# A change to a kernel

A Trainium2 kernel in Tile. Each change is traced through the code before it is run; then its result is given, and at the end why.

## The inputs

From the reference program:

~~~python
D_MODEL = 2048
BATCH = 1
SEQ = 256
DEPTH = 1
D_MIX = D_MODEL
SSD_WIDTH = D_MIX // 2
ATT_WIDTH = D_MIX - SSD_WIDTH
SSD_HEAD_DIM = 64
SSD_HEADS = SSD_WIDTH // SSD_HEAD_DIM
SSD_GROUPS = 2
SSD_STATE = 128
SSD_CHUNK = 128
CONV_WIDTH = 4
CONV_CH = SSD_WIDTH + 2 * SSD_GROUPS * SSD_STATE
ATT_HEAD_DIM = 64
ATT_HEADS = ATT_WIDTH // ATT_HEAD_DIM
ATT_KV_HEADS = 4
ATT_GROUP = ATT_HEADS // ATT_KV_HEADS
KV_WIDTH = ATT_KV_HEADS * ATT_HEAD_DIM
CMP_BLOCK = 32
CMP_STRIDE = 16
CMP_HIDDEN = 256
SEL_BLOCK = 64
N_SELECT = 16
WINDOW = 512
Q_BLOCK = 128
N_BRANCH = 3
ROPE_THETA = 500000.0
ROPE_DIM = ATT_HEAD_DIM // 4
D_FF = -((-8 * D_MODEL) // (3 * 256)) * 256
NORM_EPS = 1e-6
NEG_INF = -1e30
FORCE_SCORE = 1e4
IN_WIDTHS = (SSD_WIDTH, CONV_CH, SSD_HEADS, ATT_WIDTH, KV_WIDTH, KV_WIDTH, KV_WIDTH, KV_WIDTH, KV_WIDTH, KV_WIDTH, ATT_HEADS * N_BRANCH)
D_IN = sum(IN_WIDTHS)
D_MIX_2 = D_MODEL
D_FOX = D_MIX_2 // 2
D_HGRN = D_MIX_2 - D_FOX
FOX_HEADS = 8
def setup_inputs(seed=0):
    out = dict(first_inputs(seed))
    for name, value in second_inputs(seed + 1).items():
        if name != "x":
            out[name + "_2"] = value
    return out
def setup_inputs(seed=0):
    import zlib
    import numpy as np
    out = dict(_drawn_inputs(seed))
    spreads = {}
    factors = {'conv_b': 2.723,
     'cmp_pe_k': 8.0,
     'g_mix_pre_2': 2.698,
     'g_hgrn_out_2': 34.892,
     'g_mix_post_2': 32.732,
     'g_ffn_pre_2': 41.439,
     'conv_b_2': 40.329,
     'g_ffn_post_2': 187.303,
     'g_ple_in_2': 189.705,
     'g_ple_post_2': 200.0}
    for name, (base, spread) in spreads.items():
        noise = np.random.default_rng([zlib.crc32(name.encode()), seed]).standard_normal(out[name].shape)
        drawn = base * np.exp(spread * noise) if base else spread * noise
        out[name] = jnp.asarray(drawn.astype(out[name].dtype))
    for name, factor in factors.items():
        out[name] = (out[name] * factor).astype(out[name].dtype)
    return out
~~~

## The kernel

This version passes the check below. Parts that the changes do not touch are left out, as marked.

~~~python
from contextlib import ExitStack
import numpy as np
import concourse.bass as bass
import concourse.tile as tile
from concourse import mybir
F32 = mybir.dt.float32
F32R = mybir.dt.float32r
U32 = mybir.dt.uint32
AF = mybir.ActivationFunctionType
OP = mybir.AluOpType
AX = mybir.AxisListType
T = 256
D = 2048
KD = D // 128
FF = 5632
NF = FF // 128
EPS = 1e-6
NEG = -1e30
HEADS = 16
# ... lines 20 to 27 stand in the diff
def _columns(table, spec):
    at = 0
    for name, n in spec:
        table[name] = (at, at + n)
        at += n
    return at
N_PAR = _columns(PAR, [
# ... lines 35 to 41 stand in the diff
    ("ident", 128), ("tri", 128), ("ones", 128), ("after", 128), ("cos", 16), ("sin", 16),
    ("causal", 256), ("cmp_bias", 30), ("cmp_keep", 30), ("diag8", 8), ("hg", 768),
])
def constants():
    c = np.zeros((128, N_CST), np.float32)
    def put(name, a):
        lo, hi = CST[name]
        c[:len(a), lo:hi] = np.asarray(a, np.float32).reshape(len(a), hi - lo)
    i = np.arange(128)
# ... lines 51 to 71 left out
    put("hg", hg)
    return c
class Net:
    def __init__(self, ctx, tc, a, out):
        self.tc, self.nc, self.a, self.out = tc, tc.nc, a, out
        self.fix = ctx.enter_context(tc.tile_pool(name="fix", bufs=1))
# ... lines 78 to 86 stand in the diff
        return (eng or self.nc.vector).tensor_tensor(out, x, y, op=op)
    def stt(self, out, x, s, y, op0, op1, **kw):
        return self.nc.vector.scalar_tensor_tensor(out, x, s, y, op0=op0, op1=op1, **kw)
    def ts(self, out, x, s1, s2, op0, op1=None, eng=None):
        kw = {} if op1 is None else {"op1": op1}
        return (eng or self.nc.vector).tensor_scalar(out, x, s1, s2, op0=op0, **kw)
    def mm(self, out, l, r, start=True, stop=True):
        return self.nc.tensor.matmul(out, l, r, start=start, stop=stop, skip_group_check=True)
    def slot(self, shape, name, dt=F32, tag="keep"):
        return self.big.tile(shape, dt, name=name, tag=tag, bufs=SLOTS[tag][0])
    def small(self, shape, name):
        return self.wk.tile(shape, F32, name=name, tag="m1", bufs=6)
    def bank(self, shape, name="m", tag="a"):
        return self.mp.tile(shape, F32, name=name, tag=tag, bufs=BANKS[tag])
    def reserve(self, t):
# ... lines 102 to 108 stand in the diff
    def cst(self, name, rows=128):
        lo, hi = CST[name]
        return self.cst_t[:rows, lo:hi]
    def operand(self, n, name, tag="keep"):
        per = SLOTS[tag][1] // 2
        tiles = [self.slot([128, per, 2, T], f"{name}{i}", F32R, tag) for i in range(-(-n // per))]
        return [tiles[k // per][:, k % per] for k in range(n)]
    def hidden(self, name):
        return self.operand(28, name) + self.operand(16, name + "w", "work")
    def split(self, xs, k, x, gain=None):
        t = xs[k]
        if gain is None:
            self.act(t[:, 0], x)
            self.tt(t[:, 1], x, t[:, 0].bitcast(F32), OP.subtract)
        else:
            self.act(t[:, 0], x, scale=gain)
            self.stt(t[:, 1], x, gain, t[:, 0].bitcast(F32), OP.mult, OP.subtract)
    def weights(self, src, n):
        nc = self.nc
        raw = self.ring.tile([128, RING], F32, name="raw", tag="raw", bufs=4)
        hi = self.ring.tile([128, RING], F32R, name="hi", tag="hi")
        lo = self.ring.tile([128, RING], F32R, name="lo", tag="lo")
# ... lines 131 to 137 left out
    def lin_b(self, src, ft, ks, xs, step):
        ps = self.st.tile([128, 2, T], F32, name="psb", tag="st")
        k0, last = ks[0], ks[-1]
        for at in range(k0, last + 1, step):
            n = min(step, last + 1 - at)
            with self.urgent():
                hi, lo = self.weights(src[ft, :, at:at + n, :], n * 128)
# ... lines 145 to 150 left out
    def lead_b(self, src, n, xs, feed=None):
        ps = [self.st.tile([128, 2, T], F32, name=f"psl{f}", tag="st") for f in range(n)]
        for at in range(0, KD, 2):
            if feed:
                feed(at)
            with self.urgent():
                hi, lo = self.weights(src[:n, :, at:at + 2, :].rearrange("f p k c -> p f (k c)"), n * 256)
# ... lines 158 to 164 left out
    def joined(self, ps):
        c = self.wk.tile([128, T], F32, name="jc", tag="jc")
        self.act(c, ps[:, 1])
        m = self.wk.tile([128, T], F32, name="jm", tag="jm")
        self.tt(m, ps[:, 0], c, OP.add)
        return m
    def lin_a(self, src, c, w, xs, step, ps=None):
        if ps is None:
            ps = [self.st.tile([128, 512], F32, name=f"psa{i}", tag="st") for i in range(2)]
        for at in range(0, len(xs), step):
# ... lines 175 to 185 stand in the diff
                    self.mm(p, xh, l, start=False, stop=False)
                    self.mm(p, xl, h, start=False, stop=k == len(xs) - 1)
        return ps
    def scaled(self, out, ps, r):
        self.turn ^= 1
        if self.turn:
            self.act(out, ps, scale=r)
        else:
            self.ts(out, ps, r, None, OP.mult)
    def chunk(self, src, c, w, xs, step, r, dst):
        ps = self.lin_a(src, c, w, xs, step)
        lo, hi = c * w, (c + 1) * w
        with self.urgent():
            for b, e, t, at in dst:
                x, y = max(lo, b), min(hi, e)
                if x < y:
                    for i in range(2):
                        self.scaled(t[:, i, at + x - b:at + y - b], ps[i][:, x - lo:y - lo], r[:, i:i + 1])
    def sum_squares(self, acc, k, x, scale=1.0):
        if k == 0:
            self.act(acc, x, AF.Square, scale=scale)
        else:
            sq = self.wk.tile([128, T], F32, name="sq", tag="sq", bufs=2)
            self.act(sq, x, AF.Square, scale=scale)
# ... lines 210 to 216 stand in the diff
        if n > 16:
            self.act(r, m, AF.Ln)
            self.act(r, r, AF.Exp, scale=-0.5)
        else:
            self.tt(r, m, self.mhalf[:, :n], OP.pow, self.nc.gpsimd)
        self.tt(q, r, r, OP.mult)
        self.stt(q, q, -0.5, m, OP.mult, OP.mult)
        self.stt(r, q, 1.5, r, OP.add, OP.mult)
        return r
    def across(self, acc, name, tag):
        p = self.bank([128, T], name, tag) if tag else self.st.tile([128, T], F32, name=name, tag="st")
        self.mm(p, self.cst("ones"), acc)
# ... lines 229 to 236 stand in the diff
            self.mm(p[:, i:i + 1], rb[:1, i * 128:(i + 1) * 128], self.cst("ones", 1)[:, :1])
        r = self.fix.tile([128, 2], F32, name=name, tag="rcol", bufs=2)
        self.nc.vector.tensor_copy(r, p)
        return r
    def flip(self, out, x):
        self.nc.tensor.transpose(out, x, self.cst("ident")[:x.shape[0], :x.shape[0]])
    def moved(self, out, ps):
        self.turn ^= 1
        if self.turn:
            self.act(out, ps)
        else:
            self.nc.vector.tensor_copy(out, ps)
    def load(self):
        nc = self.nc
        self.par_t = self.fix.tile([128, N_PAR], F32, name="par")
        self.cst_t = self.fix.tile([128, N_CST], F32, name="cst")
        self.h = self.fix.tile([128, KD, T], F32, name="h")
        self.mhalf = self.fix.tile([128, 16], F32, name="mhalf")
        nc.vector.memset(self.mhalf, -0.5)
        with self.urgent():
            nc.sync.dma_start(self.par_t[:, :16], self.a["par"][:, :16])
    def first_operand(self):
        self.acc = self.fix.tile([128, T], F32, name="acc0", tag="acc", bufs=2)
        self.xs = self.operand(KD, "xs", "operand")
        def feed(k):
            nc = self.nc
# ... lines 263 to 270 stand in the diff
        return feed
    def feature_tile(self, out, src, ft, xs, rb):
        ps = self.lin_b(src, ft, range(KD), xs, 8)
        with self.urgent():
            self.tt(out, self.joined(ps), rb, OP.mult)
    def cmp_columns(self):
        self.kc = self.slot([128, 4, T], "kc")
        for ft in range(4):
            self.feature_tile(self.kc[:, ft], self.a["w_cmp"], ft, self.xs, self.rb)
# ... lines 280 to 291 stand in the diff
        nc, a = self.nc, self.a
        g = []
        for v in range(2):
            pe = self.par("pe_v" if v else "pe_k").rearrange("p (a k) -> p a k", a=2)
            g0 = self.slot([128, 2, 2, 16, 16], f"g0{v}", tag="work")
            nc.gpsimd.memset(g0[:, :, :, N_CMP:], 0.0)
            for f in range(2):
                src = self.kc[:, 2 * v + f]
                for par in range(2):
# ... lines 301 to 311 left out
        for at in range(0, 16, 4):
# ... lines 313 to 335 left out
    def cmp_tables(self):
        nc = self.nc
        hid, w2 = self.compressed()
        p = self.bank([128, 4, 16], "kcmp")
        for k in range(2):
            self.mm(p.rearrange("p g i -> p (g i)"), w2[:, 0, k].rearrange("p a d -> p (a d)"), hid[:, k, :64],
                    start=k == 0, stop=k == 1)
        self.kb = self.fix.tile([128, 4, 2, 15], F32, name="kb")
        nc.gpsimd.memset(self.kb, 0.0)
        for s in range(2):
            nc.vector.tensor_copy(self.kb[s * 64:(s + 1) * 64, :, s], p[s * 64:(s + 1) * 64, :, :N_CMP])
        self.vb = []
        hv = hid[:, :, 64:].rearrange("p k (g i) -> p k g i", g=4)
        for half in range(2):
            p = self.bank([120, 64], "vcmp")
            hh = self.small([128, 2, 2, 4, 15], "hh")
            for k in range(2):
                nc.vector.tensor_copy(hh[:, k], hv[:, k, 2 * half:2 * half + 2, None, :N_CMP].to_broadcast([128, 2, 4, 15]))
            for k in range(2):
                self.mm(p, hh[:, k].rearrange("p g j i -> p (g j i)"), w2[:, 1, k, 0], start=k == 0, stop=k == 1)
            v = self.small([120, 64], "vc")
            nc.vector.tensor_copy(v, p)
            vb = self.misc[:120, 512 * half:512 * half + 512].rearrange("p (h d) -> p h d", h=8)
            self.tt(vb, v[:, None, :].to_broadcast([120, 8, 64]),
                    self.cst("diag8", 120)[:, :, None].to_broadcast([120, 8, 64]), OP.mult)
            self.vb.append(vb)
# ... lines 362 to 368 left out
    def rope(self, dst, src, n, tag):
        c = self.cst("cos").rearrange("p (a d) -> p a d", a=2)[:, :, None, :].to_broadcast([128, 2, n, 8])
        s = self.cst("sin").rearrange("p (a d) -> p a d", a=2)[:, :, None, :].to_broadcast([128, 2, n, 8])
        t = [self.small([128, 2, 16, 8], f"rp{i}")[:, :, :n] for i in range(4)]
        x1, x2 = src[:, :, :, 0:8], src[:, :, :, 8:16]
        self.tt(t[0], x1, c, OP.mult)
        self.tt(t[1], x2, s, OP.mult)
        self.tt(t[2], x2, c, OP.mult)
        self.tt(t[3], x1, s, OP.mult)
        for d in dst:
            self.tt(d[:, :, :, 0:8], t[0], t[1], OP.subtract)
            self.tt(d[:, :, :, 8:16], t[2], t[3], OP.add)
    def flipped_pairs(self, src, name):
        out = self.slot([128, 8, T], name)
        for j in range(0, 8, 2):
            p = self.bank([128, 2, 2, 128], "fl", "b")
            for q in range(2):
                for i in range(2):
# ... lines 387 to 408 stand in the diff
        for i in range(2):
            p = self.bank([128, 16, 15], "cs")
            for j in range(8):
                self.mm(p[:, 2 * j:2 * j + 2], qu[:, j, i * 128:(i + 1) * 128], self.kb[:, j // 2])
            s = self.small([128, 16, 15], "cmps")
            mx = self.small([128, 16], "cmpm")
            bias = self.cst("cmp_bias").rearrange("p (a i) -> p a i", a=2)[:, i, None, :].to_broadcast([128, 16, 15])
            keep = self.cst("cmp_keep").rearrange("p (a i) -> p a i", a=2)[:, i, None, :].to_broadcast([128, 16, 15])
            self.tt(s, p, bias, OP.add)
            nc.vector.tensor_reduce(mx, s, axis=AX.X, op=OP.max)
            self.tt(s, s, mx[:, :, None].to_broadcast([128, 16, 15]), OP.subtract)
            self.act(s, s, AF.Exp, scale=0.125)
            nc.vector.tensor_reduce(mx, s, axis=AX.X, op=OP.add)
            nc.vector.reciprocal(mx, mx)
            self.tt(mx, mx, self.gate[:, i, :, 0], OP.mult)
            self.tt(s, s, keep, OP.mult)
            self.tt(s, s, mx[:, :, None].to_broadcast([128, 16, 15]), OP.mult)
            pt = self.bank([120, 2, 128], "cpt", "b")
            for half in range(2):
                self.flip(pt[:, half], s[:, 8 * half:8 * half + 8].rearrange("p h i -> p (h i)"))
            t = self.misc[:120, 1024 + 256 * i:1280 + 256 * i].rearrange("p (a t) -> p a t", a=2)
            self.moved(t, pt)
            self.pc.append(t)
# ... lines 432 to 435 left out
    def nsa_group(self, g, i, ma):
# ... lines 437 to 442 left out
        for q in range(2):
            scores = self.slot([128, 2, 2, T], "ns", tag="work")
            st = self.small([128, 2, 2, 2], "nst")
            for j in range(2):
# ... lines 447 to 450 left out
                for r in range(2):
                    x, lo, s = scores[:, j, r, :n], st[:, 0, j, r:r + 1], st[:, 1, j, r:r + 1]
# ... lines 453 to 479 left out
    def to_operand(self, xs, k0, src, gain=None):
        for j in range(0, 8, 2):
            p = self.bank([128, 2, 2, 128], "fl", "b")
            for q in range(2):
                for i in range(2):
                    self.flip(p[:, q, i], src[:, i, (j + q) * 128:(j + q + 1) * 128])
            for q in range(2):
                x = p[:, q].rearrange("p a b -> p (a b)")
                self.split(xs, k0 + j + q, x, None if gain is None else gain[:, j + q:j + q + 1])
    def ssd_columns(self):
        a = self.a
        cw = self.par("conv_w").rearrange("p (f j) -> p f j", j=4)
        cb = self.par("conv_b")
        self.xc = self.slot([128, 8, T], "xc")
        self.bc = self.slot([128, 4, T], "bc", tag="work")
        feed = self.first_operand()
        lead = self.lead_b(a["w_xbc"], 3, self.xs, feed)
        for ft in range(12):
            u = self.wk.tile([128, T], F32, name="cu", tag="cv", bufs=3)
            if ft < 3:
                with self.urgent():
                    m = self.joined(lead[ft])
                    if ft == 0:
                        self.rb = self.norm(self.acc, "n0", "c")
                        self.r = self.columns(self.rb, "r0", "c")
                    self.tt(u, m, self.rb, OP.mult)
            else:
                self.feature_tile(u, a["w_xbc"], ft, self.xs, self.rb)
            y = self.xc[:, ft] if ft < 8 else self.bc[:, ft - 8]
            with self.urgent():
                self.act(y, u, AF.Identity, scale=cw[:, ft, 3:4], bias=cb[:, ft:ft + 1])
                for s in range(1, 4):
                    self.stt(y[:, s:], u[:, :T - s], cw[:, ft, 3 - s:4 - s], y[:, s:], OP.mult, OP.add)
            if ft % 4 == 3:
# ... lines 514 to 523 stand in the diff
        def row(name):
            return self.par(name)[:, None, :].to_broadcast(n)
        x, e, q, s2 = (self.small(n, f"dt_{s}") for s in "xeqs")
        self.dt = self.fix.tile(n, F32, name="dt")
        self.tt(x, self.ug[:, :, 48:64], row("dt_bias"), OP.add)
        self.stt(e, x, -1.0, x, OP.mult, OP.min)
        self.act(e, e, AF.Exp)
        self.ts(q, e, 2.0, None, OP.add)
# ... lines 532 to 538 left out
        self.ts(x, x, 0.0, None, OP.max)
        self.stt(self.dt, q, 2.0, x, OP.mult, OP.add)
        al = self.fix.tile([128, 16], F32, name="al")
        self.act(al, self.par("a_log"), AF.Exp)
        self.adt = self.fix.tile(n, F32, name="adt")
        self.stt(self.adt, self.dt, -1.0, al[:, None, :].to_broadcast(n), OP.mult, OP.mult)
        p = self.bank([128, 3, 16], "ac")
        for c in range(2):
            self.mm(p[:, c], self.cst("tri"), self.adt[:, c])
# ... lines 548 to 556 stand in the diff
            for f in range(0, 8, 4):
# ... lines 558 to 564 stand in the diff
        for g in range(2):
            self.flip(p[:, g], self.bc[:, g, :128])
        self.misc2 = self.slot([128, 2048], "misc2")
        bt = self.misc2[:, 512:768].rearrange("p (g s) -> p g s", g=2)
# ... lines 569 to 575 stand in the diff
            self.mm(p, bt[:, g], xd[:, 8 * g:8 * g + 8].rearrange("p h d -> p (h d)"))
            self.moved(st[:, g], p)
        self.state = st
        p = self.bank([128, 2, 2, 128], "cb")
        for g in range(2):
            for c in range(2):
                s = slice(c * 128, (c + 1) * 128)
                self.mm(p[:, g, c], self.bc[:, g, s], self.bc[:, 2 + g, s])
        self.cbm = self.misc2[:, :512].rearrange("p (g s) -> p g s", g=4)
# ... lines 585 to 630 stand in the diff
        self.tt(h, h, ps[:, 1], OP.add)
    def ffn_hidden(self, gate, up):
        self.act(gate, gate, AF.Silu)
        v = self.wk.tile([128, T], F32, name="hv", tag="hv")
        self.tt(v, gate, up, OP.mult)
        return v
    def block1(self):
        a = self.a
        self.load()
        self.ssd_columns()
        self.att_columns([0])
        self.ssd_steps()
        self.ssd_tokens()
# ... lines 644 to 665 stand in the diff
            with self.urgent():
                self.add_to_h(ft, ps)
# ... lines 668 to 673 stand in the diff
                if ft == 0:
                    rb = self.norm(acc, "n1", "c")
                g = self.joined(pg)
                self.tt(g, g, rb, OP.mult)
                self.act(g, g, AF.Silu)
            pu = self.lin_b(a["w_up"], ft, range(KD), xs, 8)
            with self.urgent():
                u = self.joined(pu)
                self.tt(u, u, rb, OP.mult)
# ... lines 683 to 685 left out
    def between(self, hs):
# ... lines 687 to 689 left out
        acc = self.fix.tile([128, T], F32, name="acc2", tag="acc", bufs=2)
        acc_w = self.fix.tile([128, T], F32, name="acc3", tag="acc", bufs=2)
        self.xs = self.operand(KD, "x2", "operand")
        for ft in range(KD):
# ... lines 694 to 722 left out
    def hgrn_head(self, h, f, q):
# ... lines 724 to 730 left out
        self.act(t, t, AF.Ln, bias=1.0)
# ... lines 732 to 769 left out
        st = w[:, :2].rearrange("p a b -> p (a b)")[:, :384].rearrange("p (c t) -> p c t", c=3)
# ... lines 771 to 814 left out
    def fox(self, ms):
# ... lines 816 to 824 left out
        self.act(t, t, AF.Ln, bias=1.0)
        self.stt(uf, uf, 0.0, t, OP.min, OP.subtract)
        scale = 128.0 ** -0.5
        self.ts(uf, uf, -(128.0 ** 0.5), None, OP.mult)
        lo, hi = CST["tri"][0], CST["ones"][1]
        tri2, tri = self.cst_t[:, lo:hi], self.cst("tri")
        mask = self.cst("causal")
        for h in range(8):
# ... lines 833 to 844 left out
            st = self.small([128, 2, 2], "fst")
            for c, (b, e, m) in enumerate(((0, 128, mask[:, 128:]), (128, 384, mask))):
                nc.vector.tensor_tensor_reduce(p[:, b:e], ps[:, b:e], m, op0=OP.add, op1=OP.min, scale=-scale,
                                               scalar=3e38, accum_out=st[:, 0, c:c + 1])
                self.act(p[:, b:e], p[:, b:e], AF.Exp, scale=-1.0, bias=st[:, 0, c:c + 1],
                         accum_out=st[:, 1, c:c + 1])
            nc.vector.reciprocal(st[:, 1], st[:, 1])
            for c, (b, e) in enumerate(((0, 128), (128, 384))):
                self.ts(p[:, b:e], p[:, b:e], st[:, 1, c:c + 1], None, OP.mult)
            pt = self.bank([128, 3, 128], "fpt", "b")
            for c in range(3):
                self.flip(pt[:, c], p[:, 128 * c:128 * c + 128])
            t = w[:, :384]
            self.moved(t, pt.rearrange("p a b -> p (a b)"))
            o = self.bank([128, T], "fo", "c")
            v = self.fv[:, :, 128 * h:128 * h + 128]
            self.mm(o, v[:, 0], t[:, :256], stop=False)
            self.mm(o[:, 128:], v[:, 1], t[:, 256:], start=False)
            self.split(ms, h, o)
    def add_normed(self, y, acc, name, xs, gain, acc2):
        rb = self.norm(acc, name)
        for k in range(KD):
            t = self.wk.tile([128, T], F32, name="jm", tag="jm")
            h = self.h[:, k]
            self.tt(t, y[k], rb, OP.mult)
            self.tt(h, h, t, OP.add)
            self.split(xs, k, h, gain[:, k:k + 1])
            self.sum_squares(acc2, k, h)
    def wide(self, name, tag="keep"):
        t = [self.slot([128, 8, T], f"{name}{i}", tag=tag) for i in range(2)]
        return [x[:, k] for x in t for k in range(8)]
    def column(self, name):
        return self.fix.tile([128, T], F32, name=name, tag="acc", bufs=2)
    def project(self, pr, c, tags):
        ps = [self.bank([128, 512], f"pj{c}{i}", t) for i, t in enumerate(tags)]
        return self.lin_a(self.a["w_proj"], c, 512, pr, 2, ps)
    def mixed(self):
        a = self.a
        self.hgrn()
        ms = self.operand(8, "mf")
# ... lines 885 to 889 left out
        ms = ms + self.operand(8, "mh")
        self.to_operand(ms, 8, self.ob)
        for ft in range(KD):
# ... lines 893 to 896 left out
        acc = self.column("acc4")
        for ft in range(KD):
# ... lines 899 to 905 left out
    def ffn2(self, mix, acc):
        a = self.a
        xs, acc2 = self.operand(KD, "xg", "operand"), self.column("acc5")
        with self.urgent():
            self.add_normed(mix, acc, "n4", xs, self.par("ffn_pre"), acc2)
        cw = self.par("conv_w2").rearrange("p (f j) -> p f j", j=3)
        cb = self.par("conv_b2")
        hs = self.hidden("hg")
        rb, gate = None, None
        lead = self.lead_b(a["w_up2"], 3, xs)
        for n in range(2 * NF):
            ft = n // 2 + NF * (n % 2)
            ps = lead[n] if n < len(lead) else self.lin_b(a["w_up2"], n, range(KD), xs, 8)
            with self.urgent():
                if rb is None:
                    rb = self.norm(acc2, "n5")
                u = self.joined(ps)
                self.tt(u, u, rb, OP.mult)
                y = self.wk.tile([128, T], F32, name="cv", tag="cv", bufs=3)
                self.act(y, u, AF.Identity, scale=cw[:, ft, 2:3], bias=cb[:, ft:ft + 1])
                for s in (1, 2):
                    self.stt(y[:, s:], u[:, :T - s], cw[:, ft, 2 - s:3 - s], y[:, s:], OP.mult, OP.add)
                if n % 2 == 0:
                    self.act(y, y, AF.Silu)
# ... lines 930 to 934 left out
        acc = self.column("acc6")
        for ft in range(KD):
# ... lines 937 to 943 left out
    def block2(self):
        a, nc = self.a, self.nc
        mix, acc = self.mixed()
# ... lines 947 to 952 left out
        ff, acc = self.ffn2(mix, acc)
# ... lines 954 to 963 left out
        xs, acc2 = self.operand(KD, "xp"), self.column("acc7")
        with self.urgent():
            self.add_normed(ff, acc, "n6", xs, self.par("ple_in"), acc2)
        rows = self.slot([128, 2048], "rows")
        nc.scalar.dma_start(rows, a["row"])
        ss = self.fix.tile([128, 2, 4], F32, name="ess")
        eg = [self.slot([128, 2, 1024], f"eg{i}") for i in range(1)] + [late]
        r = None
        ht = []
        for c in range(4):
            ps = self.lin_a(a["w_pg"], c, 512, xs, 2)
            with self.urgent():
                if r is None:
                    r = self.columns(self.norm(acc2, "n7"), "r7")
                for i in range(2):
                    g = self.slot([128, 512], "sig", tag="work")
                    self.act(g, ps[i], AF.Sigmoid, scale=r[:, i:i + 1])
                    e = eg[c // 2][:, i, 512 * (c % 2):512 * (c % 2) + 512]
                    self.tt(e, g, early[c][i] if c < 2 else e, OP.mult)
                    self.act(g, e, AF.Square, accum_out=ss[:, i, c:c + 1])
                    self.tt(e, e, rows[:, 512 * c:512 * c + 512], OP.mult, nc.gpsimd)
            if c < 2:
                t = self.slot([128, 2, 1024], f"ht{c}", tag="operand" if c else "keep")
                ht.append(t)
# ... lines 988 to 994 left out
        with self.urgent():
            nc.vector.tensor_reduce(s, ss, axis=AX.X, op=OP.add)
            r = self.rsqrt(s, 2, "n8r", 1.0 / D)
            for c in range(4):
                for i in range(2):
                    at = slice(512 * (c % 2), 512 * (c % 2) + 512)
# ... lines 1001 to 1011 left out
def tiles_b(w, cols):
    w = w[:, cols]
    k, n = w.shape
    return np.ascontiguousarray(w.reshape(k // 128, 128, n // 128, 128).transpose(2, 1, 0, 3))
def tiles_a(w, width):
    k, n = w.shape
    return np.ascontiguousarray(w.reshape(k // 128, 128, n // width, width).transpose(2, 1, 0, 3))
def by_feature(v):
    return np.asarray(v).reshape(-1, 128).T
def layout(i):
    i = {k: np.asarray(v) for k, v in i.items()}
    p = np.zeros((128, N_PAR), np.float32)
    def put(name, v):
        lo, hi = PAR[name]
        p[:, lo:hi] = v
    for name, key in (("attn", "attn_norm_w"), ("ffn", "ffn_norm_w"), ("final", "final_norm_w"),
                      ("mix_pre", "g_mix_pre_2"), ("mix_post", "g_mix_post_2"), ("ffn_pre", "g_ffn_pre_2"),
                      ("ffn_post", "g_ffn_post_2"), ("ple_in", "g_ple_in_2"),
                      ("conv_b", "conv_b"), ("ssd_norm", "ssd_norm_w"), ("conv_b2", "conv_b_2")):
        put(name, by_feature(i[key]))
    put("conv_w", i["conv_w"][0].reshape(4, 12, 128).transpose(2, 1, 0).reshape(128, 48))
    put("conv_w2", i["conv_w_2"][0].reshape(3, 88, 128).transpose(2, 1, 0).reshape(128, 264))
# ... lines 1034 to 1050 stand in the diff
    d["cmp_w2"] = np.ascontiguousarray(np.broadcast_to(w2, (2, 128, 2, 2, 64)))
    for key in ("w_out", "w_gate", "w_up", "w_down"):
        d[key] = tiles_b(i[key][0], slice(None))
    w = i["w_in_2"][0]
    d["w_fq"], d["w_fk"] = tiles_b(w, slice(0, 1024)), tiles_b(w, slice(1024, 2048))
    d["w_fv"] = tiles_a(w[:, 2048:3080], 344)
    d["w_hq"], d["w_hf"] = tiles_b(w, slice(3080, 4104)), tiles_b(w, slice(4104, 5128))
    d["w_hi"], d["w_hg"] = tiles_a(w[:, 5128:6152], 512), tiles_a(w[:, 6152:], 512)
# ... lines 1059 to 1077 left out
~~~

## The check

Each version is built for the chip and then run in the instruction-level simulator with its race detector on. The run must end, and the outputs must be finite and agree with the reference within bounds. A version can fail by a data race, a semaphore race, a deadlock, NaN or inf, wrong values, a read of memory that it has not written, or a refusal by the build. The simulator fills memory that was never written with NaN and refuses most reads of bytes that still belong to an earlier tile. Tile gives a tile its slot at its first write; tiles of one tag take their slots in the order in which the code first writes them, while other ready work may be reordered; a deadlock over slots is found when the kernel is built. The race detector takes semaphore waits and drains, with what follows from them, as order. Queue order serves between TensorE's matmuls and transposes, except in the row-tile case below; on another engine it does not order a compute instruction's write after an earlier compute instruction's read, whatever the distance. It also counts as data races, when nothing orders them, two engines on one PSUM bank and 32-partition quadrant, reads included; two matmuls from different row tiles of one tiling mode into one bank and quadrant; and two Pool instructions in which different Q7 cores both read or both write the same 16 partitions, the cores being counted from each operand's start partition. A wait on an engine's compute instruction covers its earlier compute instructions. Most reads of SBUF or PSUM bytes last written under another tensor's name are refused, padding included.

## Change 1, to the kernel above

~~~diff
--- before.py
+++ after.py
@@ -20,8 +20,9 @@
 N_CMP = 15
 WA = 424
 RING = 1024
-LATE = 6
-BANKS = {"a": 2, "b": 1, "c": 1}
+Q = {"z": 4000, "ws": 4000, "wa": 4000}
+LATE = 12
+BANKS = {"a": 2, "b": 2, "c": 1}
 SLOTS = {"keep": (7, 8), "operand": (4, 8), "work": (8, 4)}
 PAR = {}
 CST = {}
@@ -35,7 +36,7 @@
     ("attn", 16), ("ffn", 16), ("final", 16), ("mix_pre", 16), ("mix_post", 16), ("ffn_pre", 16),
     ("ffn_post", 16), ("ple_in", 16),
     ("conv_w", 48), ("conv_b", 12), ("ssd_norm", 8), ("conv_w2", 264), ("conv_b2", 88),
-    ("pe_k", 32), ("pe_v", 32), ("dt_bias", 16), ("a_log", 16), ("d_skip", 16), ("b_fox", 8),
+    ("pe_k", 32), ("pe_v", 32), ("dt_bias", 16), ("a_log", 16), ("d_skip", 8), ("b_fox", 8),
     ("g_hgrn", 128),
 ])
 N_CST = _columns(CST, [
@@ -78,9 +79,9 @@
         self.big = ctx.enter_context(tc.tile_pool(name="big", bufs=1))
         self.ring = ctx.enter_context(tc.tile_pool(name="ring", bufs=3))
         self.wk = ctx.enter_context(tc.tile_pool(name="wk", bufs=2))
-        self.st = ctx.enter_context(tc.tile_pool(name="st", bufs=4, space=bass.MemoryType.PSUM))
+        self.st = ctx.enter_context(tc.tile_pool(name="st", bufs=8 - sum(BANKS.values()), space=bass.MemoryType.PSUM))
         self.mp = ctx.enter_context(tc.tile_pool(name="mp", bufs=2, space=bass.MemoryType.PSUM))
-        self.turn = 0
+        self.turn, self.ahead = 0, 4000
     def act(self, out, in_, f=AF.Copy, **kw):
         return self.nc.scalar.activation(out, in_, f, **kw)
     def tt(self, out, x, y, op, eng=None):
@@ -102,7 +103,7 @@
         t = t[:, 0, :1] if len(t.shape) == 3 else t[:, :1]
         self.nc.gpsimd.memset(t.bitcast(F32), 0.0)
     def urgent(self):
-        return self.tc.high_priority(offset=4000)
+        return self.tc.high_priority(offset=self.ahead)
     def par(self, name):
         lo, hi = PAR[name]
         return self.par_t[:, lo:hi]
@@ -175,11 +176,11 @@
             n = min(step, len(xs) - at)
             with self.urgent():
                 hi, lo = self.weights(src[c, :, at:at + n, :], n * w)
-            for j in range(n):
-                k = at + j
-                x = xs[k]
-                h, l = hi[:, j * w:(j + 1) * w], lo[:, j * w:(j + 1) * w]
-                for i in range(2):
+            for i in range(2):
+                for j in range(n):
+                    k = at + j
+                    x = xs[k]
+                    h, l = hi[:, j * w:(j + 1) * w], lo[:, j * w:(j + 1) * w]
                     p = ps[i][:, :w]
                     xh, xl = x[:, 0, i * 128:(i + 1) * 128], x[:, 1, i * 128:(i + 1) * 128]
                     self.mm(p, xh, h, start=k == 0, stop=False)
@@ -210,7 +211,8 @@
             self.tt(acc, acc, sq, OP.add, self.nc.vector if k == KD - 1 else self.nc.gpsimd)
     def rsqrt(self, p, n, name, scale, out=None):
         if n > 16:
-            r, m, q = out, self.small([128, n], name + "m"), self.small([128, n], name + "q")
+            r = out
+            m, q = (self.wk.tile([128, n], F32, name=name + x, tag="jm") for x in "mq")
         else:
             r, m, q = (self.fix.tile([128, n], F32, name=name + x, tag=f"rs{n}{x}", bufs=3) for x in "rmq")
         self.ts(m, p, scale, EPS, OP.mult, OP.add)
@@ -229,8 +231,8 @@
         return p
     def row(self, name):
         return self.fix.tile([128, T], F32, name=name, tag="rbc", bufs=2)
-    def norm(self, acc, name, tag=None):
-        return self.rsqrt(self.across(acc, name + "s", tag), T, name, 1.0 / D, self.row(name))
+    def norm(self, acc, name, tag=None, scale=1.0 / D):
+        return self.rsqrt(self.across(acc, name + "s", tag), T, name, scale, self.row(name))
     def columns(self, rb, name, tag=None):
         p = self.bank([128, 2], name, tag) if tag else self.st.tile([128, 2], F32, name=name, tag="st")
         for i in range(2):
@@ -263,8 +265,8 @@
             with self.urgent():
                 nc.sync.dma_start(self.h[:, k:k + 2], self.a["x"][:, k:k + 2])
                 if k == LATE:
-                    nc.scalar.dma_start(self.cst_t, self.a["cst"])
-                    nc.scalar.dma_start(self.par_t[:, 16:], self.a["par"][:, 16:])
+                    nc.sync.dma_start(self.cst_t, self.a["cst"])
+                    nc.sync.dma_start(self.par_t[:, 16:], self.a["par"][:, 16:])
                 for j in (k, k + 1):
                     self.split(self.xs, j, self.h[:, j], self.par("attn")[:, j:j + 1])
                     self.sum_squares(self.acc, j, self.h[:, j])
@@ -280,12 +282,14 @@
     def att_columns(self, chunks):
         if 0 in chunks:
             self.ug = self.fix.tile([128, 2, 72], F32, name="ug")
+            self.uq = self.slot([128, 2, 1024], "uq")
+            self.dst = [(0, 72, self.ug, 0), (72, 1096, self.uq, 0)]
+        elif 2 in chunks:
             self.uk = self.slot([128, 2, 512], "uk", tag="work")
-            self.dst = [(0, 72, self.ug, 0), (72, 584, self.uk, 0)]
+            self.dst.append((1096, 1608, self.uk, 0))
         else:
-            self.uq = self.slot([128, 2, 1024], "uq")
             self.uv = self.slot([128, 2, 512], "uv", tag="work")
-            self.dst += [(584, 1608, self.uq, 0), (1608, 2120, self.uv, 0)]
+            self.dst.append((1608, 2120, self.uv, 0))
         for c in chunks:
             self.chunk(self.a["w_att"], c, WA, self.xs, 2, self.r, self.dst)
     def compressed(self):
@@ -387,22 +391,20 @@
                     self.flip(p[:, q, i], src[:, i, (j + q) * 128:(j + q + 1) * 128])
             self.moved(out[:, j:j + 2].rearrange("p a b -> p (a b)"), p.rearrange("p a b c -> p (a b c)"))
         return out
-    def nsa_operands(self):
-        nc = self.nc
+    def nsa_queries(self):
         self.gates()
-        self.misc = self.slot([128, 2048], "misc")
+        qu = self.flipped_pairs(self.uq, "qu")
+        q = self.uq.rearrange("p a (n d) -> p a n d", n=16)
+        self.rope([q], q, 16, "q")
+        self.qt = self.flipped_pairs(self.uq, "qt")
+        self.cmp_scores(qu)
+    def nsa_keys(self):
         kd = self.slot([128, 2, 8, 2, 64], "kd")
         src = self.uk.rearrange("p a (n d) -> p a n d", n=8)
         for i in range(2):
             self.moved(kd[:, i], src[:, i, :, None, :].to_broadcast([128, 8, 2, 64]))
         self.rope([kd[:, :, :, 0], kd[:, :, :, 1]], src, 8, "k")
         self.kt = self.flipped_pairs(kd.rearrange("p a n c d -> p a (n c d)"), "kt")
-        qu = self.flipped_pairs(self.uq, "qu")
-        self.cmp_tables()
-        self.cmp_scores(qu)
-        q = self.uq.rearrange("p a (n d) -> p a n d", n=16)
-        self.rope([q], q, 16, "q")
-        self.qt = self.flipped_pairs(self.uq, "qt")
     def cmp_scores(self, qu):
         nc = self.nc
         self.pc = []
@@ -514,10 +516,6 @@
                 y = self.xc[:, ft - 3:ft + 1] if ft < 8 else self.bc
                 y = y.rearrange("p a b -> p (a b)")
                 self.act(y, y, AF.Silu)
-    def z_columns(self):
-        self.z = self.slot([128, 2, 1024], "z")
-        for c in range(2):
-            self.chunk(self.a["w_z"], c, 512, self.xs, 2, self.r, [(0, 1024, self.z, 0)])
     def ssd_steps(self):
         nc = self.nc
         n = [128, 2, 16]
@@ -548,9 +546,8 @@
         self.mm(p[:, 2], self.cst("after"), self.adt[:, 0])
         self.acum = self.fix.tile([128, 3, 16], F32, name="acum")
         nc.vector.tensor_copy(self.acum, p)
-        self.ea = self.fix.tile([128, 2, 16], F32, name="ea")
-        self.act(self.ea, self.acum[:, 1:3], AF.Exp)
-        self.tt(self.ea[:, 1], self.ea[:, 1], self.dt[:, 0], OP.mult)
+        self.ea = self.fix.tile([128, 16], F32, name="ea")
+        self.act(self.ea, self.acum[:, 2], AF.Exp)
     def ssd_tokens(self):
         self.xt = self.slot([128, 2, 1024], "xt")
         for c in range(2):
@@ -558,7 +555,9 @@
                 p = self.bank([128, 4, 128], "fl", "b")
                 for j in range(4):
                     self.flip(p[:, j], self.xc[:, f + j, c * 128:(c + 1) * 128])
-                self.moved(self.xt[:, c, f * 128:(f + 4) * 128], p.rearrange("p a b -> p (a b)"))
+                self.tt(self.xt[:, c, f * 128:(f + 4) * 128].rearrange("p (h d) -> p h d", d=64),
+                        p.rearrange("p a (h d) -> p (a h) d", d=64),
+                        self.dt[:, c, 2 * f:2 * f + 8, None].to_broadcast([128, 8, 64]), OP.mult)
     def ssd_states(self):
         nc = self.nc
         p = self.bank([128, 2, 128], "fl", "b")
@@ -569,7 +568,7 @@
         self.moved(bt, p)
         xd = self.slot([128, 16, 64], "xdd", tag="work")
         self.tt(xd, self.xt[:, 0].rearrange("p (h d) -> p h d", h=16),
-                self.ea[:, 1, :, None].to_broadcast([128, 16, 64]), OP.mult)
+                self.ea[:, :, None].to_broadcast([128, 16, 64]), OP.mult)
         st = self.slot([128, 2, 512], "stt", tag="work")
         for g in range(2):
             p = self.bank([128, 512])
@@ -585,46 +584,60 @@
         self.tt(self.cbm, p.rearrange("p g c l -> p (g c) l"), self.cst("tri")[:, None, :].to_broadcast([128, 4, 128]), OP.mult)
     def ssd_mix(self):
         nc = self.nc
-        self.y = self.slot([128, 2, 1024], "y")
+        self.y = self.slot([128, 8, T], "y")
         for c in range(2):
-            self.tt(self.y[:, c].rearrange("p (h d) -> p h d", h=16),
-                    self.xt[:, c].rearrange("p (h d) -> p h d", h=16),
-                    self.par("d_skip")[:, :, None].to_broadcast([128, 16, 64]), OP.mult, nc.gpsimd)
-        for c in range(2):
+            at = slice(128 * c, 128 * c + 128)
             for g in range(2):
-                yp = self.bank([128, 8, 64], "yp", "c")
+                yp = self.bank([128, 4, 128], "yp", "c")
                 dec = self.slot([128, 8, 128], "dec", tag="work")
+                er = self.slot([128, 4, 128], "er", tag="work") if c else None
                 for q in range(2):
                     ap = self.bank([128, 4, 128], "ar")
                     d = dec[:, 4 * q:4 * q + 4]
                     for j in range(4):
                         h = 8 * g + 4 * q + j
                         self.mm(ap[:, j], self.adt[:, c, h:h + 1].to_broadcast([128, 128]), self.cst("tri"))
-                        self.ts(d[:, j], ap[:, j], self.acum[:, c, h:h + 1], 0.0, OP.subtract, OP.min)
-                    self.act(d, d, AF.Exp)
+                        a = self.acum[:, c, h:h + 1]
+                        if j < 2:
+                            self.ts(d[:, j], ap[:, j], a, 0.0, OP.subtract, OP.min)
+                        else:
+                            self.act(d[:, j], ap[:, j], AF.Relu, scale=-1.0, bias=a)
+                    self.act(d[:, :2], d[:, :2], AF.Exp)
+                    self.act(d[:, 2:], d[:, 2:], AF.Exp, scale=-1.0)
+                    if c:
+                        for s in range(2):
+                            rows = slice(64 * s, 64 * s + 64)
+                            self.act(er[rows, 2 * q:2 * q + 2], ap[rows].rearrange("p (a s) l -> p a s l", s=2)[:, :, s], AF.Exp)
+                    self.tt(d, d, self.cbm[:, 2 * g + c, None, :].to_broadcast([128, 4, 128]), OP.mult)
                     for j in range(4):
                         h = 8 * g + 4 * q + j
-                        self.stt(d[:, j], self.cbm[:, 2 * g + c], self.dt[:, c, h:h + 1], d[:, j], OP.mult, OP.mult)
-                        self.mm(yp[:, 4 * q + j], d[:, j], self.xt[:, c, 64 * h:64 * h + 64])
-                y = self.y[:, c, 512 * g:512 * (g + 1)]
-                self.tt(y, y, yp.rearrange("p h d -> p (h d)"), OP.add)
-                if c == 1:
-                    op = self.bank([128, 8, 64], "yo", "b")
-                    self.mm(op.rearrange("p h d -> p (h d)"), self.bc[:, 2 + g, 128:], self.state[:, g])
-                    t = dec[:, :4].rearrange("p a (b d) -> p (a b) d", d=64)
-                    self.tt(t, op, self.ea[:, 0, 8 * g:8 * g + 8, None].to_broadcast([128, 8, 64]), OP.mult)
-                    self.tt(y, y, t.rearrange("p h d -> p (h d)"), OP.add, nc.gpsimd)
-    def ssd_gate(self):
-        ss = self.fix.tile([128, 2], F32, name="yss")
-        for c in range(2):
-            self.act(self.z[:, c], self.z[:, c], AF.Silu)
-        for c in range(2):
-            y = self.y[:, c]
-            self.tt(y, y, self.z[:, c], OP.mult)
-            self.act(self.z[:, c], y, AF.Square, accum_out=ss[:, c:c + 1])
-        r = self.rsqrt(ss, 2, "yr", 1.0 / 1024)
-        for c in range(2):
-            self.scaled(self.y[:, c], self.y[:, c], r[:, c:c + 1])
+                        o = yp[64 * (j % 2):64 * (j % 2) + 64, 2 * q + j // 2]
+                        self.mm(o, self.xt[:, c, 64 * h:64 * h + 64], d[:, j])
+                for j in range(4):
+                    k = 4 * g + j
+                    self.stt(self.y[:, k, at], self.xc[:, k, at], self.par("d_skip")[:, k:k + 1], yp[:, j], OP.mult, OP.add)
+                if c:
+                    op = self.bank([128, 4, 128], "yo", "b")
+                    for j in range(4):
+                        self.mm(op[:, j], self.state[:, g, 128 * j:128 * j + 128], self.bc[:, 2 + g, 128:])
+                    self.tt(er, er, op, OP.mult)
+                    y = self.y[:, 4 * g:4 * g + 4, at]
+                    self.tt(y, y, er, OP.add, nc.gpsimd)
+    def ssd_gate(self, ms):
+        z = self.slot([128, 8, T], "z")
+        acc = self.column("acc8")
+        for ft in range(8):
+            self.feature_tile(z[:, ft], self.a["w_z"], ft, self.xs, self.rb)
+            if ft % 4 == 3:
+                v = z[:, ft - 3:ft + 1].rearrange("p a b -> p (a b)")
+                with self.urgent():
+                    self.act(v, v, AF.Silu)
+                    for k in range(ft - 3, ft + 1):
+                        y = self.y[:, k]
+                        self.tt(y, y, z[:, k], OP.mult)
+                        self.split(ms, k, y, self.par("ssd_norm")[:, k:k + 1])
+                        self.sum_squares(acc, k, y)
+        return self.norm(acc, "yn", None, 1.0 / 1024)
     def add_to_h(self, ft, ps):
         h = self.h[:, ft]
         self.tt(h, h, ps[:, 0], OP.add)
@@ -644,22 +657,26 @@
         self.ssd_states()
         self.ssd_mix()
         self.cmp_columns()
-        self.att_columns(range(1, 5))
-        self.nsa_operands()
-        self.z_columns()
-        self.ssd_gate()
+        self.misc = self.slot([128, 2048], "misc")
+        self.cmp_tables()
+        self.att_columns([1, 2])
+        self.nsa_queries()
+        self.att_columns([3, 4])
+        self.nsa_keys()
         ms = self.operand(8, "ms")
-        for t in (ms[0], ms[4]):
-            self.reserve(t)
-        self.to_operand(ms, 0, self.y, self.par("ssd_norm"))
+        rb = self.ssd_gate(ms)
         ma = [self.slot([128, 4, 2, T], f"ma{i}", F32R) for i in range(2)]
         self.nsa_attention(ma)
         ms = ms + [t[:, k] for t in ma for k in range(4)]
+        self.ahead = Q["ws"]
         for ft in range(KD):
             ps = self.lin_b(a["w_out"], ft, range(8), ms, 8)
             with self.urgent():
-                self.add_to_h(ft, ps)
+                m = self.joined(ps)
+                self.tt(m, m, rb, OP.mult)
+                self.tt(self.h[:, ft], self.h[:, ft], m, OP.add, self.nc.gpsimd)
         acc = self.fix.tile([128, T], F32, name="acc1", tag="acc", bufs=2)
+        self.ahead = Q["wa"]
         xs = self.operand(KD, "xf", "operand")
         for ft in range(KD):
             ps = self.lin_b(a["w_out"], ft, range(8, 16), ms, 8)
@@ -668,6 +685,7 @@
                 self.split(xs, ft, self.h[:, ft], self.par("ffn")[:, ft:ft + 1])
                 self.sum_squares(acc, ft, self.h[:, ft])
         hs = self.hidden("hs")
+        self.ahead = 4000
         for ft in range(NF):
             pg = self.lin_b(a["w_gate"], ft, range(KD), xs, 8)
             with self.urgent():
@@ -1034,17 +1052,18 @@
     for name, key in (("pe_k", "cmp_pe_k"), ("pe_v", "cmp_pe_v")):
         pe = i[key][0].reshape(16, 2, 64).transpose(2, 1, 0).reshape(64, 32)
         put(name, np.concatenate([pe, pe], 0))
-    for name, key in (("dt_bias", "dt_bias"), ("a_log", "a_log"), ("d_skip", "d_skip"), ("b_fox", "b_fox_f_2"),
+    for name, key in (("dt_bias", "dt_bias"), ("a_log", "a_log"), ("b_fox", "b_fox_f_2"),
                       ("g_hgrn", "g_hgrn_out_2")):
         put(name, np.broadcast_to(i[key][0][None], (128, i[key].shape[-1])))
+    put("d_skip", by_feature(np.repeat(i["d_skip"][0], 64)))
     d = {"x": np.ascontiguousarray(i["x"][0].reshape(T, KD, 128).transpose(2, 1, 0)), "par": p, "cst": constants()}
     w = i["w_in"][0]
     d["w_cmp"] = tiles_b(w, slice(3600, 4112))
     d["w_att"] = tiles_a(np.concatenate([
         w[:, 5136:5184], w[:, 2560:2576], np.zeros((D, 8), np.float32),
-        w[:, 4112:4368], w[:, 4624:4880], w[:, 2576:3600], w[:, 4368:4624], w[:, 4880:5136]], 1), WA)
+        w[:, 2576:3600], w[:, 4112:4368], w[:, 4624:4880], w[:, 4368:4624], w[:, 4880:5136]], 1), WA)
     d["w_xbc"] = tiles_b(w, slice(1024, 2560))
-    d["w_z"] = tiles_a(w[:, :1024], 512)
+    d["w_z"] = tiles_b(w, slice(0, 1024))
     d["cmp_w1"] = np.ascontiguousarray(
         np.stack([i["cmp_w1_k"][0], i["cmp_w1_v"][0]]).reshape(2, 16, 128, 256).transpose(0, 2, 1, 3))
     w2 = np.stack([i["cmp_w2_k"][0], i["cmp_w2_v"][0]]).reshape(2, 2, 128, 1, 64).transpose(0, 2, 1, 3, 4)
~~~

### Trace

1. The hunks in order.
 - Constants: `Q`, `LATE` 6 to 12, `BANKS["b"]` 1 to 2; the `d_skip` column count goes 16 to 8.
 - `st` pool: 4 buffers to `8 - sum(BANKS.values())`; `self.ahead` feeds `urgent()`.
 - `lin_a`: the loops over `i` and `j` are swapped.
 - `rsqrt` for n > 16: `m` and `q` move from tag `m1` (6 buffers) to `wk` tag `jm`; `norm` gets a `scale`.
 - `first_operand`: `cst` and the rest of `par` load on the SP queue, at k = 12.
 - `att_columns`: column order and `dst` split are new; `nsa_operands` becomes `nsa_queries` and `nsa_keys`.
 - `ssd_steps`, `ssd_tokens`, `ssd_states`: `ea` shrinks to [128, 16]; dt is multiplied into `xt`.
 - `ssd_mix`: `y` is feature-major; `yp` is written in 64-partition halves; `er` is new.
 - `ssd_gate`: `z` by `feature_tile`, split into `ms`, norm returned.
 - `block1`: new order; the first half of `w_out` is scaled by `rb`.
 - `layout`: `d_skip`, `w_att` and `w_z` repacked.

2. PSUM count. `BANKS` sums to 2 + 2 + 1 = 5, so `st` has 3 buffers and the total is 8 banks. The Trainium skill's PSUM page gives 8 banks of 2 KiB per partition. A `[128, 2, T]` fp32 tile is 2 x 256 x 4 = 2048 bytes, one bank. The total fits.

3. Three `st` slots at the first lead. `lead_b(a["w_xbc"], 3, ...)` takes psl0, psl1 and psl2, all three. At ft = 0 the norm is called with tag `"c"`, so its PSUM tile is a `mp` bank and not an `st` one. The PSUM side is free there.

4. The `jm` tag at that same place. `wk` is opened with `bufs=2`, and no `jm` tile passes its own `bufs`, so `jm` has two slots. Who holds them when the first norm runs? The code order at ft = 0 is:
 - `m = self.joined(lead[ft])`, whose result is `self.wk.tile([128, T], F32, name="jm", tag="jm")`, written by `self.tt(m, ps[:, 0], c, OP.add)`;
 - `self.rb = self.norm(self.acc, "n0", "c")`;
 - `self.r = self.columns(...)`;
 - `self.tt(u, m, self.rb, OP.mult)`, the last read of the joined `m`.

5. Inside that norm, `rsqrt(p, T, ...)` has n = 256 > 16, so it takes `m, q = (self.wk.tile([128, n], F32, name=name + x, tag="jm") for x in "mq")`. First writes in `jm` order:
 - joined m, slot 0;
 - n0m, slot 1, by `self.ts(m, p, scale, EPS, ...)`;
 - n0q, by `self.tt(q, r, r, OP.mult)`, which needs a third slot.

6. Can either slot come free before n0q is written?
 - Slot 0 is released after `self.tt(u, m, self.rb, OP.mult)`. It reads `self.rb`, whose last write is `self.stt(r, q, 1.5, r, OP.add, OP.mult)`, which reads n0q.
 - Slot 1 is released after its last reader, `self.stt(q, q, -0.5, m, OP.mult, OP.mult)`, which reads and writes n0q.
 Both releases depend on n0q, and n0q waits for one of them.

7. Could reordering break the cycle? Writing n0m and n0q before the joined `m` would, but tiles of one tag are first written in code order, and `joined` stands before `norm` here. Moving the multiply ahead of rb's last write would read rb unfinished, which Tile's dependency tracking excludes. `urgent()` changes priority only. Before the change `m` and `q` were in `m1` with 6 slots, so `jm` held just the joined tile. The cycle is new and lies on every schedule, at the first norm of the kernel.

8. A second place of the same kind, in `ffn2`. `lead_b(a["w_up2"], 3, xs)` holds all three `st` slots. Then `rb = self.norm(acc2, "n5")` has no tag, so `across` asks for a fourth `st` tile. psl0 is released only by the reads in `u = self.joined(ps)`, whose `jm` tile comes after n5m and n5q in tag order. n5m is written from the `across` tile. So the `across` tile waits for psl0, psl0 for the joined write, that for n5m, and n5m for the `across` tile. With four `st` slots there was one spare. This is also a closed cycle.

9. `block2`, n7: two `lin_a` tiles plus the `across` tile are three `st` slots. The `across` tile is freed by the `ts` that writes n7m, and the `columns` tile follows it. `block1`, n1: `rb = self.norm(acc, "n1", "c")` stands before `g = self.joined(pg)`, so no joined tile is awaiting rb there. Both close.

10. Attention columns with WA = 424. Chunk 0 covers 0 to 424: ug 72 and uq 352. Chunks 1 and 2 cover 424 to 1272: uq up to 1096, then uk up to 1272. Chunks 3 and 4 finish uk at 1608 and uv at 2120. `layout` packs 48 + 16 + 8, then 1024, 256 + 256, 256 + 256, which matches.

11. `ssd_mix` arithmetic. `xt` now carries dt, `d` is the masked decay times `cbm`, and `self.mm(o, self.xt[...], d[:, j])` gives [64, 128] per head. Head h = 8g + 4q + j lands at feature tile 4g + 2q + j // 2, half j % 2, as `yp` is indexed. The Relu form makes max(a - ap, 0), then Exp with scale -1, equal to exp(min(ap - a, 0)). `er` is filled for both halves and both q before its product with `op`. `d_skip` repeats each head over 64 features, which agrees. The Pool add reads `er` and `y`, both in SBUF, so it is legal.

12. `keep` has 7 slots. Up to `misc` the live tiles are xc, uq, xt, misc2, y, kc, misc, seven. xc and xt are last read in `ssd_mix` among the printed lines, so later tiles can follow. In `ssd_gate` y, misc, qt, kt, z, ms0 and ms1 make seven, and ma0 and ma1 follow once y and z end. No cycle shows. Uses of `misc2` in left-out lines cannot be checked.

13. Weighing. The cycle of steps 5 to 7 is met first: three `jm` tiles must be live together in two slots, at ft = 0 of `ssd_columns`, independent of schedule. Step 8 gives a second cycle later. Nothing before them is a refusal of an operand or of space in the printed lines. The forecast is a slot deadlock, found when the kernel is built.

Verdict before the run: it deadlocks (chance of passing: 3 in 100).

### Result

The version deadlocked.

~~~text
DeadlockException: Deadlock detected!
Tile n0q_330 (needed by I-334, InstTensorTensor from kernel.py::88) is waiting for a slot of tag 'jm' of pool 'wk' (bufs=2); all of that tag's slots are held by jm_324, n0m_329.
Tile psb_424 (needed by I-431, InstMatmult from kernel.py::95) is waiting for a slot of tag 'st' of pool 'st' (bufs=3); all of that tag's slots are held by psb_368, psl1_87, psl2_88.
Tile jc_413 (needed by I-414, InstActivation from kernel.py::86) is waiting for a slot of tag 'jc' (without tag= or offset=, a tile's tag is its name) of pool 'wk' (bufs=2); all of that tag's slots are held by jc_348, jc_358.
Tile hi_503 (needed by I-506, InstActivation from kernel.py::86) is waiting for a slot of tag 'hi' (without tag= or offset=, a tile's tag is its name) of pool 'ring' (bufs=3); all of that tag's slots are held by hi_426, hi_448, hi_481.
Tile raw_612 (needed by I-615, InstDMACopy from kernel.py::135) is waiting for a slot of tag 'raw' (without tag= or offset=, a tile's tag is its name) of pool 'ring' (bufs=4); all of that tag's slots are held by raw_502, raw_535, raw_557, raw_590.
If the tiles on a line above must be live at the same time, raise bufs= for their tag or give some of them another tag.
  line 1092, in kernel: with tile.TileContext(nc, schedule_with_timeline_sim=True) as tc, ExitStack() as ctx:
~~~

## Trying a fix

Steps 5 to 7 found this fault. The first line of the message is their cycle: n0q_330 waits for one of the 2 `jm` slots, held by jm_324 and n0m_329. The norm's scratch must leave `jm`; `m1`, with 6 slots, serves every caller, and this also opens step 8's cycle.

~~~diff
--- before.py
+++ after.py
@@ -213,5 +213,5 @@
         if n > 16:
             r = out
-            m, q = (self.wk.tile([128, n], F32, name=name + x, tag="jm") for x in "mq")
+            m, q = (self.small([128, n], name + x) for x in "mq")
         else:
             r, m, q = (self.fix.tile([128, n], F32, name=name + x, tag=f"rs{n}{x}", bufs=3) for x in "rmq")
~~~

n0m and n0q no longer compete with the joined tile. `m1` already holds 256-float rope tiles, so no SBUF is added. In `ffn2`, the joined copy of psl0 can now finish before rb, which frees an `st` slot for n5's `across` tile. What remains is three `st` slots in left-out lines, and the new `ssd_mix` and `keep` order. A pass is more likely than not. Chance of passing: 75 in 100.

The patched version passed the check.

The run confirms that the build ends and the outputs pass in the simulator; the patched version was not run on a chip. The patch cures the fault and gives up one part of the change, the move of `m` and `q` from `m1`. "must leave `jm`" is too strong: writing n0m and n0q before the joined tile would also open n0's cycle, by step 7. That order alone would leave step 8's cycle, since in `ffn2` the norm already stands before `joined`; that cycle would need its own change. No further printed place needs mending.

## Why change 1 failed

The rule, from the message and the checker's description, is that tiles of a tag take slots in the order in which the code writes them, and a further tile waits for a holder's release. If every holder's release itself needs the waiting tile, no schedule exists. Before the change, `m` and `q` were `m1` tiles with six slots, so a joined tile held across the norm took nothing from them.

On a chip. The build stops while the instructions are being ordered, so no program exists and nothing reaches a chip.

The trace in hindsight. The forecast of a deadlock was right, and by the right cause. Steps 4 to 7 decided it, and they hold.

Step 8's second cycle holds on the printed code of the failing version. It was not seen by itself: the `st` line of the message concerns psb_424, not n5. It passes through the shared `jm` tag, since the joined write has to follow n5m there. The patched version leaves `rb = self.norm(acc2, "n5")` untagged and `st` at three slots, and it builds. With the scratch in `m1`, the joined tile can be written first and psl0 released, so the lost `st` slot alone was no deadlock.

Step 12 leaves uses of `misc2` in left-out lines open, and the first result did not settle them, nor the arithmetic of steps 10 and 11. The patched version passes with those parts as they were, so the check finds no fault in them.

To carry over. When scratch tiles move to another pool tag, list in code order every tile of that tag alive around each call, including one the caller holds across it, and compare with `bufs`. Where there are more tiles than slots, the fault is that every holder's release itself waits for the tile that needs the slot; if one release can come first, that tile only waits. Count the write order within the tag as a wait too: in step 8 it makes the joined tile wait for n5m. When a pool loses a slot, repeat the count where a caller holds several tiles of it, as `lead_b` does, and ask what each release waits for.
